# A change to a kernel

A Trainium2 kernel in raw Bass. Each change is traced through the code before it is run; then its result is given, and at the end why.

## The inputs

From the reference program:

~~~python
D_MODEL = 1024
BATCH = 1
SEQ = 512
DEPTH = 1
HEAD_DIM = 64
N_HEADS = 8
N_KV_HEADS = 2
GROUP = N_HEADS // N_KV_HEADS
WINDOW = 128
BLOCK = 128
ATTN_SCALE = HEAD_DIM ** -0.5
ATTN_WIDTH = N_HEADS * HEAD_DIM
KV_WIDTH = N_KV_HEADS * HEAD_DIM
CONV_GROUPS = 8
CONV_WIDTH = CONV_GROUPS * 64
CONV_K = 3
IN_WIDTH = ATTN_WIDTH + 2 * KV_WIDTH + 3 * CONV_WIDTH + 2 * D_MODEL
D_FF = 2816
FFN_CONV_K = 3
NORM_EPS = 1e-5
HEAD_DIM_2 = D_MODEL // 16
NSA_HEADS = 6
NSA_KV_GROUPS = 2
NSA_HPG = NSA_HEADS // NSA_KV_GROUPS
CMP_BLOCK = 32
CMP_STRIDE = 16
CMP_HIDDEN = 2 * HEAD_DIM_2
SLC_BLOCK = 64
SLC_TOPN = 16
WINDOW_2 = 512
NSA_QBLOCK = 64
FORCE_BONUS = 1000.0
NEG_BIG = -1e30
LB_FLOOR = 1e-30
SB_HEADS = 4
SB_QBLOCK = 128
HG_HEADS = 6
HG_KDIM = HEAD_DIM_2
HG_VDIM = HEAD_DIM_2
HG_CHUNK = 64
NUM_BUCKETS = 32
MAX_DISTANCE = 128
D_NSA = NSA_HEADS * HEAD_DIM_2
D_KV = NSA_KV_GROUPS * HEAD_DIM_2
D_SB = SB_HEADS * HEAD_DIM_2
D_HG = HG_HEADS * HG_VDIM
LN_EPS = 1e-5
def setup_inputs(seed=0):
    out = dict(first_inputs(seed))
    for name, value in second_inputs(seed + 1).items():
        if name != "x":
            out[name + "_2"] = value
    return out
def setup_inputs(seed=0):
    import zlib
    import numpy as np
    out = dict(_drawn_inputs(seed))
    spreads = {}
    factors = {'sinks': 8.0,
     'ffn_norm': 3.853,
     'cmp_pos_2': 8.0,
     'w_ck1_2': 5.496,
     'w_ck2_2': 5.618,
     'hg_norm_w_2': 5.923,
     'ln_b_2': 2.667,
     'rel_bias_2': 5.353}
    for name, (base, spread) in spreads.items():
        noise = np.random.default_rng([zlib.crc32(name.encode()), seed]).standard_normal(out[name].shape)
        drawn = base * np.exp(spread * noise) if base else spread * noise
        out[name] = jnp.asarray(drawn.astype(out[name].dtype))
    for name, factor in factors.items():
        out[name] = (out[name] * factor).astype(out[name].dtype)
    return out
~~~

## The kernel

This version passes the check below. Parts that the changes do not touch are left out, as marked.

~~~python
from contextlib import ExitStack
import numpy as np
import concourse.bass as bass
from concourse import mybir
F = mybir.dt.float32
FR = mybir.dt.float32r
U32 = mybir.dt.uint32
ALU = mybir.AluOpType
ACT = mybir.ActivationFunctionType
AX = mybir.AxisListType
P = 128
S = 512
D = 1024
NEG = -1e30
BIG = 3e38
NF = 22
W1 = 0
SLOT_Q = [0, 1, 2, 3]
SLOT_K = 4
SLOT_V = 5
SLOT_CONV = 6
SLOT_GATE = 18
SLOT_WOUT = 42
SLOT_FFN = 50
N_HALF = 22 + 12
# ... lines 26 to 28 left out
SLOT_WOUT2 = SLOT_B2 + N_B2
N_SLOTS = SLOT_WOUT2 + 8
PP_B = 0
PP_G1 = 34
PP_G2 = 42
PP_CW = 50
PP_FW = 62
PP_LB = 194
PP_HG = 197
PP_N = 200
C_ID = 0
C_BAND = 128
C_STRICT = 384
C_NTRI = 512
C_LEV = 640
C_ROW = 640 + 1792
C_ONE = C_ROW + 1
C_N = C_ONE + 128
LEVELS = [64, 32, 16, 8, 4, 2, 1]
R_VB = 0
R_SINK = 128
R_N = 136
SLACK = 3.0
class Queue:
    def __init__(self, sem, us, when):
        self.sem, self.count, self.items, self.seen = sem, 0, [], {}
        self.us, self.when, self.now = us, when, 0.0
    def wait(self, *toks):
        for t in toks:
            if t is None:
                continue
            if isinstance(t, dict):
                t = list(t.values())
            if isinstance(t, list):
                self.wait(*t)
                continue
            sem, value = t
            self.now = max(self.now, self.when[sem.name, value])
            if self.seen.get(sem.name, 0) < value:
                self.seen[sem.name] = value
                self.items.append(lambda e, sem=sem, value=value: e.wait_ge(sem, value))
    def do(self, fn, *waits, us=None):
        self.wait(*waits)
        self.count += 1
        self.items.append(lambda e: fn(e).then_inc(self.sem, 1))
        self.now += us or self.us
        self.when[self.sem.name, self.count] = self.now + 0.2
        return (self.sem, self.count)
    def quiet(self, fn, *waits, us=None):
        self.wait(*waits)
        self.now += us or self.us
        self.items.append(fn)
    def dma(self, out, in_, sem, value, *waits, us=4.0):
        self.wait(*waits)
        self.items.append(lambda e: e.dma_start(out, in_).then_inc(sem, 16))
        self.when[sem.name, value] = self.now + us
        return (sem, value)
    def play(self, e):
        for f in self.items:
            f(e)
class Bank:
    def __init__(self, ap):
        self.ap, self.free = ap, []
class Banks:
    def __init__(self, banks):
        self.idle = list(banks)
    def get(self):
        return self.idle.pop(0) if self.idle else None
    def give(self, bank, toks):
        bank.free = toks
        self.idle.append(bank)
def take(banks):
    yield from until(lambda: banks.idle)
    return banks.get()
def until(cond):
    while not cond():
        yield cond
def leaves(toks):
    if toks is None:
        return []
    if isinstance(toks, dict):
        toks = list(toks.values())
    if isinstance(toks, list):
        return [x for t in toks for x in leaves(t)]
    return [toks]
class Sides:
    def __init__(self, pe, others, when):
        self.pe, self.others, self.when, self.lanes = pe, others, when, []
    def add(self, makers, depth):
        self.lanes.append((list(makers), [], depth))
    def ready_at(self, need):
        if callable(need):
            return 0.0 if need() else None
        return max([self.when[s.name, v] for s, v in leaves(need)], default=0.0)
    def step(self, force=False):
# ... lines 124 to 140 left out
        return True
    def run(self, main, slack):
        before = -1.0
        for _ in main:
            stuck = self.pe.now == before
            while max(q.now for q in self.others) < self.pe.now + slack and self.step():
                stuck = False
            if stuck:
                assert self.step(True)
            before = self.pe.now
    def finish(self):
        while self.step(True):
            pass
def program(nc, wp, x, pp, cst, rows, brow, relb, oneh, w1c, w2c, posT, out, dbg=None):
    ctx = ExitStack()
    with ctx:
        def sem(name):
            return ctx.enter_context(nc.semaphore(name))
        def sb(name, shape, dt=F, c=ctx):
            return c.enter_context(nc.sbuf_tensor(name, shape, dt))
        when = {}
        pe, act, dve, pool, sp = (Queue(sem("q_" + n), us, when) for n, us in (
            ("pe", 0.12), ("act", 0.7), ("dve", 0.6), ("pool", 0.5), ("sp", 0.1)))
        NR = NH = 3
        s_w = [sem(f"s_w{i}") for i in range(NR)]
        s_par = sem("s_par")
        s_x = [sem(f"s_x{i}") for i in range(4)]
        s_misc = [sem(f"s_m{i}") for i in range(10)]
        s_out = sem("s_out")
        psum = [ctx.enter_context(nc.psum_tensor(f"ps{i}", [P, S], F)) for i in range(8)]
        banks = Banks([Bank(p) for p in psum])
        sides = Sides(pe, (act, dve), when)
# ... lines 173 to 175 left out
        XH = sb("XH", [P, 8, S], FR)
        XL = sb("XL", [P, 8, S], FR)
        H = sb("H", [P, 4, D])
        PPt = sb("PPt", [P, PP_N])
        C = sb("C", [P, C_N])
        RW = sb("RW", [P, R_N])
        st = sb("st", [P, 64])
        ID = C[:, C_ID:C_ID + 128]
        x2_dram = nc.dram_tensor("x2_dram", [S, D], F, kind="Internal").ap()
        vec_dram = nc.dram_tensor("vec_dram", [P, 6, 1024], F, kind="Internal").ap()
        t_x = []
        for t in range(4):
            t_x.append(act.dma(H[:, t, :], x[t * P:(t + 1) * P, :], s_x[t], 16))
        act.dma(C[:, :], cst, s_par, 16)
        act.dma(PPt[:, :], pp, s_par, 32)
        t_par = act.dma(RW[:, :], rows.partition_broadcast(P), s_par, 48)
        widths = [1024] * N_SLOTS
        for hf in range(2):
            for c in range(2):
# ... lines 195 to 197 left out
        t_w, t_hi, t_lo, t_used = {}, {}, {}, {}
        def load(i):
            if i < N_SLOTS:
                w = widths[i]
                t_w[i] = sp.dma(raw[i % NR][:, 0:w], wp[i, :, 0:w], s_w[i % NR], 16 * (i // NR + 1),
                                t_hi.get(i - NR), t_lo.get(i - NR))
        def split(i):
            if i < N_SLOTS and i not in t_hi:
                w = widths[i]
                r, h, lo = raw[i % NR][:, 0:w], whi[i % NH][:, 0:w], wlo[i % NH][:, 0:w]
                t_hi[i] = act.do(lambda e: e.copy(h, r), t_w[i], t_used.get(i - NH), us=1.1)
                t_lo[i] = dve.do(lambda e: e.tensor_tensor(lo, r, h.bitcast(F), ALU.subtract),
                                 t_hi[i], t_used.get(i - NH), us=1.1)
                load(i + NR)
        for i in range(NR):
            load(i)
        def slot(i):
            for j in range(i, i + NH):
                if j - NH < 0 or (j - NH) in t_used:
                    split(j)
            pe.wait(t_hi[i], t_lo[i])
            return whi[i % NH], wlo[i % NH]
        def mm3(out_, ah, al, bh, bl, start, stop_):
            pe.quiet(lambda e: e.matmul(out_, ah, bh, start=start, stop=False), us=0.21)
            pe.quiet(lambda e: e.matmul(out_, ah, bl, start=False, stop=False), us=0.21)
            return lambda e: e.matmul(out_, al, bh, start=False, stop=stop_)
        def fm(i, evac, Xh=None, Xl=None, x_tok=None, nk=8, wk=0, last=True):
            Xh, Xl = Xh or XH, Xl or XL
            b = yield from take(banks)
            wh, wl = slot(i)
            pe.wait(b.free, None if isinstance(x_tok, dict) else x_tok)
            for k in range(nk):
                if isinstance(x_tok, dict):
# ... lines 231 to 242 left out
        def tm(i0, width, nk, evac, Xh=None, Xl=None, x_tok=None, per=2):
            Xh, Xl = Xh or XH, Xl or XL
            bs = []
            for t in range(4):
                bs.append((yield from take(banks)))
            for s0 in range(0, nk, per):
                i = i0 + s0 // per
                ks = range(s0, min(s0 + per, nk))
                wh, wl = slot(i)
                for t in range(4):
                    b = bs[t]
                    if s0 == 0:
                        pe.wait(b.free)
                    for k in ks:
                        if x_tok is not None:
                            pe.wait(x_tok[k])
                        ws = slice((k - s0) * width, (k - s0 + 1) * width)
                        ts = slice(t * P, (t + 1) * P)
                        f = mm3(b.ap[:, 0:width], Xh[:, k, ts], Xl[:, k, ts], wh[:, ws], wl[:, ws],
                                k == 0, k == nk - 1)
                        if k == ks[-1]:
                            tok = pe.do(f, us=0.21 * width / 512)
                        else:
                            pe.quiet(f, us=0.21 * width / 512)
                            yield
                    if t == 3:
                        t_used[i] = tok
                    if ks[-1] == nk - 1:
                        banks.give(b, evac(t, b.ap, tok))
                    yield
        def drain(g):
            for _ in g:
                pass
        def chain(*gs):
            for g in gs:
                yield from g
        def par(col, n=1):
            return PPt[:, col:col + n]
        def split_out(src, hi, lo, *waits, scale=None, bias=None):
            if scale is not None:
                a = act.do(lambda e: e.activation(hi, src, ACT.Identity, scale=scale), *waits)
                d = dve.do(lambda e: e.scalar_tensor_tensor(lo, src, scale, hi.bitcast(F), ALU.mult, ALU.subtract), a, *waits)
            elif bias is not None:
                a = act.do(lambda e: e.activation(hi, src, ACT.Identity, bias=bias), *waits)
                d = dve.do(lambda e: e.scalar_tensor_tensor(lo, src, bias, hi.bitcast(F), ALU.add, ALU.subtract), a, *waits)
            else:
                a = act.do(lambda e: e.copy(hi, src), *waits)
                d = dve.do(lambda e: e.tensor_tensor(lo, src, hi.bitcast(F), ALU.subtract), a, *waits)
            return [a, d]
        def rms_cols(t_h, base, eps, junk):
            sq = []
            for t in range(4):
                sq.append(act.do(lambda e, t=t: e.activation(junk, H[:, t, :], ACT.Square,
                                                             accum_out=st[:, base + t:base + t + 1]),
                                 t_h[t], sq[-1] if sq else None))
            cs = slice(base, base + 4)
            e0 = dve.do(lambda e: e.tensor_scalar(st[:, cs], st[:, cs], 1.0 / D, eps, ALU.mult, ALU.add), sq)
            a = act.do(lambda e: e.activation(st[:, cs], st[:, cs], ACT.Sqrt), e0)
            return dve.do(lambda e: e.reciprocal(st[:, cs], st[:, cs]), a)
        def to_XT(src, t_src, x_free, gcol=None):
            toks = {}
            for k in range(8):
                b = banks.get()
                pe.wait(b.free, t_src)
                for t in range(4):
                    f = lambda e, b=b, k=k, t=t: e.transpose(b.ap[:, t * P:(t + 1) * P], src[:, t, k * P:(k + 1) * P], ID)
                    if t == 3:
                        tok = pe.do(f)
                    else:
                        pe.quiet(f)
                toks[k] = split_out(b.ap[:, :], XH[:, k, :], XL[:, k, :], tok, x_free,
                                    scale=None if gcol is None else par(gcol + k))
                banks.give(b, toks[k])
            return toks
        p1 = ExitStack()
        junk = sb("junk", [P, D], F, p1)
        XS = sb("XS", [P, 4, D], F, p1)
        t_r = rms_cols(t_x, 0, 1e-5, junk[:, :])
        t_xs = []
        for t in range(4):
            f = lambda e, t=t: e.tensor_scalar(XS[:, t, :], H[:, t, :], st[:, t:t + 1], None, ALU.mult)
            g = lambda e, t=t: e.activation(XS[:, t, :], H[:, t, :], ACT.Identity, scale=st[:, t:t + 1])
            t_xs.append(dve.do(f, t_r, t_x[t]) if t % 2 else act.do(g, t_r, t_x[t]))
        split(0)
        xt = to_XT(XS, [t_xs, t_par], None, PP_G1)
        t_all = [xt[k] for k in range(8)]
        p1.close()
        p1 = ExitStack()
        Q = sb("Q", [P, 4, S], F, p1)
        K = sb("K", [P, S], F, p1)
        V = sb("V", [P, 4, 128], F, p1)
        SC = sb("SC", [P, 3, 2, 256], F, p1)
        PT = sb("PT", [P, 3, 512], F, p1)
        AT = sb("AT", [P, 4, S], F, p1)
        CA = sb("CA", [P, S], F, p1)
        CB = sb("CB", [P, S], F, p1)
        CC = sb("CC", [P, S], F, p1)
        GA = sb("GA", [P, 2, 2, S], F, p1)
        small = sb("small", [P, 4, 4, 8], F, p1)
        ATH = sb("ATH", [P, 4, S], FR, p1)
        ATL = sb("ATL", [P, 4, S], FR, p1)
        CVH = sb("CVH", [P, 4, S], FR, p1)
        CVL = sb("CVL", [P, 4, S], FR, p1)
        MH = sb("MH", [P, 8, S], FR, p1)
        ML = sb("ML", [P, 8, S], FR, p1)
        nsink = small[:, 3, 3, :]
        t_old = t_all
        t_q, t_v = {}, []
        def ev_q(i):
            def f(ps, tok):
                t_q[i] = act.do(lambda e: e.activation(Q[:, i, :], ps[:, :], ACT.Identity, bias=par(PP_B + i)), tok, t_old)
                return [t_q[i]]
            return f
        def ev_k(ps, tok):
            t_q["k"] = act.do(lambda e: e.activation(K[:, :], ps[:, :], ACT.Identity, bias=par(PP_B + 4)), tok, t_old)
            return [t_q["k"]]
        def ev_v(t, ps, tok):
            t_v.append(dve.do(lambda e: e.tensor_tensor(V[:, t, :], ps[:, 0:128], RW[:, R_VB:R_VB + 128], ALU.add),
                              tok, t_par, t_old))
            return [t_v[-1]]
# ... lines 363 to 371 left out
        def attn1(qb, i):
# ... lines 373 to 395 left out
            b = yield from take(banks)
            pe.wait(b.free, a1["l"][qb, i], a1["l"][qb, i + 4])
            for j in range(2):
                for c in range(nb):
# ... lines 400 to 408 left out
            bo = a1["o"]
            pe.wait(t_c, t_v[max(qb - 1, 0):qb + 1], bo.free)
            for j in range(2):
                h = i + 4 * j
# ... lines 413 to 434 left out
            b = yield from take(banks)
            pe.wait(b.free, g)
            for k in range(4):
                t_t = pe.do(lambda e, k=k, b=b: e.transpose(b.ap[:, k * 128:(k + 1) * 128],
# ... lines 439 to 448 left out
            def ev_cc(ps, tok):
                s["cc"] = act.do(lambda e: e.activation(CA[:, :], ps[:, :], ACT.Identity, bias=par(PP_B + 10 + c)),
                                 tok, cv["a"], t_old)
                return [s["cc"]]
# ... lines 453 to 463 left out
            def ev_cb(ps, tok):
                z = dve.do(lambda e: e.scalar_tensor_tensor(CB[:, :], ps[:, :], par(PP_B + 6 + c), CC[:, :],
                                                            ALU.add, ALU.mult), tok, s["y"])
                cv["c"] = z
                t_cv.append(split_out(CB[:, :], CVH[:, c, :], CVL[:, c, :], z, t_old))
                cv["b"] = t_cv[-1]
                return [z]
            i = SLOT_CONV + 3 * c
            return chain(fm(i, ev_cc), fm(i + 1, ev_cx), fm(i + 2, ev_cb))
        sides.add([lambda qb=qb, i=i: attn1(qb, i) for qb in range(4) for i in range(4)], 3)
        sides.run(chain(*[conv_tile(c) for c in range(4)]), SLACK)
        t_m = {}
        gaf = [None, None]
        def merge_tile(n):
            u = n % 2
            s = {}
            def ev_g(j):
                def f(ps, tok):
                    s[j] = act.do(lambda e: e.activation(GA[:, u, j, :], ps[:, :], ACT.Sigmoid,
                                                         bias=par(PP_B + 18 + 8 * j + n)), tok, gaf[u], t_old)
                    return [s[j]]
                return f
            def ev_br(j):
                def f(ps, tok):
                    s[2 + j] = dve.do(lambda e: e.tensor_tensor(GA[:, u, j, :], ps[:, :], GA[:, u, j, :], ALU.mult),
                                      tok, s[j])
                    return [s[2 + j]]
                return f
            i = SLOT_GATE + 3 * n
            yield from fm(i, ev_g(0))
            yield from fm(i + 1, ev_g(1))
            yield from until(lambda: len(t_ath) == 4)
            yield from fm(i + 2, ev_br(0), ATH, ATL, t_ath, 4, 0, last=False)
            yield from fm(i + 2, ev_br(1), CVH, CVL, t_cv, 4, 4)
            a = dve.do(lambda e: e.tensor_tensor(GA[:, u, 0, :], GA[:, u, 0, :], GA[:, u, 1, :], ALU.add), s[2], s[3])
            t_m[n] = split_out(GA[:, u, 0, :], MH[:, n, :], ML[:, n, :], a, t_old)
            gaf[u] = t_m[n]
        sides.run(chain(*[merge_tile(n) for n in range(8)]), SLACK)
        t_h = {}
        def ev_wout(c):
            def f(t, ps, tok):
                cs = slice(c * 512, c * 512 + 512)
                r = dve.do(lambda e: e.tensor_tensor(H[:, t, cs], ps[:, :], H[:, t, cs], ALU.add), tok, t_x[t],
                           t_xs)
                t_h[t] = [*t_h.get(t, []), r]
                return [r]
            return f
        for c in range(2):
            drain(tm(SLOT_WOUT + 4 * c, 512, 8, ev_wout(c), MH, ML, t_m))
        t_pe_wout = t_used[SLOT_WOUT + 7]
        p1.close()
        if dbg == 1:
            sp.dma(out.rearrange("(t p) d -> p t d", p=P), H[:, :, :], s_out, 16, [t_h[t] for t in range(4)])
            sp.wait((s_out, 16))
        if dbg is None or dbg > 1:
            pv = ExitStack()
            OH = sb("OH", [32, S], F, pv)
            RB = sb("RB", [32, 6], F, pv)
            RBB = sb("RBB", [32, 6, P], F, pv)
            VE = sb("VE", [P, 6, 1024], F, pv)
            t_old = [t_pe_wout, [t_m[n] for n in range(8)]]
            act.wait(t_old)
            dve.wait(t_old)
            sp.dma(OH[:, :], oneh, s_misc[2], 16, t_old)
            t_rb = sp.dma(RB[:, :], relb, s_misc[2], 32)
            t_rbb = dve.do(lambda e: e.tensor_copy(RBB[:, :, :], RB[:, :].rearrange("b (h o) -> b h o", o=1).to_broadcast([32, 6, P])), t_rb)
            v = [dve.do(lambda e: e.memset(VE[:, :, 512:1024], NEG))]
            for h in range(6):
                bk = banks.get()
                tk = pe.do(lambda e, h=h, bk=bk: e.matmul(bk.ap[:, :], RBB[:, h, :], OH[:, :], start=True, stop=True), t_rbb, bk.free)
                v.append(act.do(lambda e, h=h, bk=bk: e.copy(VE[:, h, 0:512], bk.ap[:, :]), tk))
                banks.give(bk, [v[-1]])
            t_v = sp.dma(vec_dram, VE[:, :, :], s_misc[6], 16, v)
            p2 = ExitStack()
            junk = sb("junk2", [P, D], F, p2)
            XS2 = sb("XS2", [P, 4, D], F, p2)
            t_r = rms_cols(t_h, 4, 1e-5, junk[:, :])
            t_xs = []
            for t in range(4):
                f = lambda e, t=t: e.tensor_scalar(XS2[:, t, :], H[:, t, :], st[:, 4 + t:5 + t], None, ALU.mult)
                g = lambda e, t=t: e.activation(XS2[:, t, :], H[:, t, :], ACT.Identity, scale=st[:, 4 + t:5 + t])
                t_xs.append(dve.do(f, t_r) if t % 2 else act.do(g, t_r))
            xt = to_XT(XS2, t_xs, t_used[SLOT_GATE + 23], PP_G2)
            p2.close()
            p2 = ExitStack()
            t_old = [xt[k] for k in range(8)]
            GH = sb("GH", [P, 11, S], FR, p2)
            GL = sb("GL", [P, 11, S], FR, p2)
            UA = sb("UA", [P, 2, 2, S], F, p2)
            uf = [None, None]
            act.wait(t_old)
            dve.wait(t_old)
            g_free = [None]
            def up_tile(hf, j):
                f_ = hf * 11 + j
                u = f_ % 2
                s = {}
                def ev(g):
                    def f(ps, tok):
                        wc = PP_FW + 3 * (f_ + NF * g)
                        A = UA[:, u, g, :]
                        a = act.do(lambda e: e.activation(A, ps[:, :], ACT.Identity, scale=par(wc + 2)), tok, uf[u])
                        b = dve.do(lambda e: e.scalar_tensor_tensor(A[:, 1:S], ps[:, 0:S - 1], par(wc + 1), A[:, 1:S],
                                                                    ALU.mult, ALU.add), a)
                        c = dve.do(lambda e: e.scalar_tensor_tensor(A[:, 2:S], ps[:, 0:S - 2], par(wc), A[:, 2:S],
                                                                    ALU.mult, ALU.add), b)
                        s[g] = c
                        if g == 0:
                            s[0] = act.do(lambda e: e.activation(A, A, ACT.Silu), c)
                        return [c]
                    return f
                i = SLOT_FFN + hf * N_HALF + 2 * j
                yield from fm(i, ev(0), x_tok=xt if f_ == 0 else None)
                yield from fm(i + 1, ev(1))
                m = dve.do(lambda e: e.tensor_tensor(UA[:, u, 0, :], UA[:, u, 0, :], UA[:, u, 1, :], ALU.mult),
                           s[0], s[1])
                t_g[j] = split_out(UA[:, u, 0, :], GH[:, j, :], GL[:, j, :], m, g_free[0])
                uf[u] = t_g[j]
            for hf in range(2):
                t_g = {}
                drain(chain(*[up_tile(hf, j) for j in range(11)]))
                t_h2 = {}
                def ev_down(c):
                    def f(t, ps, tok):
                        cs = slice(c * 512, c * 512 + 512)
                        r = dve.do(lambda e: e.tensor_tensor(H[:, t, cs], ps[:, :], H[:, t, cs], ALU.add), tok, t_xs,
                                   t_h[t])
                        t_h2[t] = [*t_h2.get(t, []), r]
                        return [r]
                    return f
                for c in range(2):
                    drain(tm(SLOT_FFN + hf * N_HALF + 22 + 6 * c, 512, 11, ev_down(c), GH, GL, t_g))
                t_h = t_h2
                g_free[0] = t_used[SLOT_FFN + hf * N_HALF + 33]
            t_old = [g_free[0], [t_g[j] for j in range(11)], t_v]
            p2.close()
            pv.close()
        if dbg == 2:
            sp.dma(out.rearrange("(t p) d -> p t d", p=P), H[:, :, :], s_out, 16, [t_h[t] for t in range(4)])
            sp.wait((s_out, 16))
        if dbg is None or dbg > 2:
            p3 = ExitStack()
            act.wait(t_old)
            dve.wait(t_old)
            A = sb("A", [P, 28248], F, p3)
            sm2 = sb("sm2", [P, 320], F, p3)
            def region(at, *shape, parts=P):
                v = A[0:parts, at:at + int(np.prod(shape))]
                if len(shape) > 1:
                    names = "abcd"[:len(shape)]
                    v = v.rearrange(f"p ({' '.join(names)}) -> p {' '.join(names)}",
                                    **dict(zip(names[1:], shape[1:])))
                return v
            HI = region(0, 4, 402)
            AV = region(1608, 4, S)
            NK = region(3656, 2, S)
            NQ = region(4680, 3, S)
            M = region(6216, 6, 512)
            MC = region(9288, 6, 4, 31)
            KCT = region(10032, 31)
            VC = region(10063, 2, 64, parts=31)
            SRC = region(10200, 2, S)
            BLK = region(11224, 16, 2, 31)
            W1 = region(12216, 2048)
            W2 = region(14264, P)
            PO = region(14392, 16)
            HC = region(14424, 2, 62)
            ME = region(14560, 6, 384)
            DEP = 4
            SC2 = region(10200, DEP, S)
            PT2 = region(12248, DEP, S)
            OT = region(14296, 2, 384)
            SQ = region(15064, 2, S)
            SK = region(16088, 2, S)
            G0 = 17112
            HG = region(G0, 3, 3, S)
            G1 = G0 + 4608
            T1 = region(G1, 2, S)
            SRX = region(G1 + 1024, S)
            KL = region(G1 + 1536, 2, S)
# ... lines 644 to 646 left out
            TA = region(G1 + 3968, 2, 1280)
            SZT = region(G0, 8, S)
            SPb = region(G1, 1280)
            AA = region(G1 + 1280, 1280)
            EE = region(G1 + 2560, 2, S)
            MX = region(G1 + 3584, 2, S)
            Y = region(3656, 4, D)
            LN = region(3656 + 4096, 2, D)
            FN = region(G1, D)
            junk = region(G1 + 1024, D)
            O = H
            QU = [H[:, 2 * u:2 * u + 2, 384:640] for u in range(2)]
            t_fn = pool.dma(FN, brow[0, :].partition_broadcast(P), s_misc[0], 16, t_old)
            t_r = rms_cols(t_h, 8, 1e-5, junk)
            t_xs = []
            for t in range(4):
                t_xs.append(dve.do(lambda e, t=t: e.scalar_tensor_tensor(
                    H[:, t, :], H[:, t, :], st[:, 8 + t:9 + t], FN, ALU.mult, ALU.mult), t_r, t_fn))
            xt = to_XT(H, t_xs, t_used[SLOT_FFN + N_HALF + 21])
            t_x2 = pool.dma(x2_dram.rearrange("(t p) d -> p t d", p=P), H[:, :, :], s_misc[8], 16, t_xs)
            t_turned = [xt[k] for k in range(8)]
            LB = sm2[:, 0:3]
            OML = sm2[:, 3:6]
            LBF = sm2[:, 6:9]
            EX = sm2[:, 9:12]
            LM = sm2[:, 12:15]
            RS = sm2[:, 16:40]
            DEX = sm2[:, 40:52]
            NMn = sm2[:, 64:136]
            Ln_ = sm2[:, 136:208]
            CF = sm2[:, 208:280]
# ... lines 678 to 691 left out
            LNEXP = "natural_log_exp_and_others"
            def ev_f(i):
                def f(ps, tok):
                    u = i % 2
                    hk, hb = HG[:, i, 1, :], HG[:, i, 2, :]
                    a = act.do(lambda e: e.activation(T1[:, u, :], ps[:, :], ACT.Sigmoid), tok, t1f[u])
                    b = act.do(lambda e: e.activation(hk, ps[:, :], ACT.Sigmoid, scale=-1.0), tok)
                    t_hk[i] = dve.do(lambda e: e.tensor_scalar(hk, hk, OML[:, i:i + 1], None, ALU.mult), b, t_lb)
                    c = act.do(lambda e: e.activation(T1[:, u, :], T1[:, u, :], ACT.Ln, bias=LBF[:, i:i + 1],
                                                      scale=OML[:, i:i + 1]), a, t_lb)
                    r = []
                    for q in range(4):
                        cs = slice(q * 128, q * 128 + 128)
                        r.append(dve.do(lambda e, cs=cs: e.tensor_tensor_scan(
                            hb[:, cs], ones, T1[:, u, cs], 0.0, ALU.mult, ALU.add), c, t_one))
                    t1f[u] = t_hb[i] = r
                    return [a, b]
                return f
            def ev_copy(dst, store, key, scale=None, after=()):
                def f(ps, tok):
                    if scale is None:
                        store[key] = act.do(lambda e: e.copy(dst, ps[:, :]), tok, *after)
                    else:
                        store[key] = act.do(lambda e: e.mul(dst, ps[:, :], scale), tok, *after)
                    return [store[key]]
                return f
            def ev_b(t, ps, tok):
                g = act.do(lambda e: e.activation(HI[:, t, 384:402], ps[:, 384:402], ACT.Sigmoid), tok)
                r = act.do(lambda e: e.copy(HI[:, t, 0:384], ps[:, 0:384]), tok)
                t_hv.append(r)
                t_g.append(g)
                return [r, g]
            def ev_a(t, ps, tok):
                t_av.append(act.do(lambda e: e.copy(AV[:, t, :], ps[:, :]), tok))
                return [t_av[-1]]
            PAIRS = [(0, 1), (1, 2), (2, 3), (0, 2), (1, 3), (0, 3)]
# ... lines 728 to 730 left out
            def hgrn(p):
# ... lines 732 to 743 left out
                for j in range(2):
                    r = slice(64 * j, 64 * j + 64)
                    bk = yield from take(banks)
                    pe.wait(bk.free, t_hk[p], t_hq[p])
                    for c in range(4):
                        cs = slice(c * 128, c * 128 + 128)
# ... lines 750 to 780 left out
                def prep(n):
                    l, u = LEVELS[n], n % 2
                    bv, o_ = v(b, l), tv(u, l)
                    mid = bv[:, :, 0, l - 1:l].to_broadcast([P, S // (2 * l), l])
                    d0 = dve.do(lambda e: e.tensor_tensor(o_[:, 0], bv[:, :, 1, :], mid, ALU.subtract), t_hb[p], hg["t"][u])
                    d1 = dve.do(lambda e: e.tensor_tensor(o_[:, 1], mid, bv[:, :, 0, :], ALU.subtract), t_hb[p], hg["t"][u])
                    return act.do(lambda e: e.activation(T1[:, u, :], T1[:, u, :], ACT.Exp), d0, d1)
                def mult(n, x):
                    l, u = LEVELS[n], n % 2
                    kv, qs, ks, t_ = v(KL[:, u, :], l), v(q, l), v(kk_, l), tv(u, l)
                    m0 = [dve.do(lambda e, r=slice(64 * j, 64 * j + 64), j=j: e.tensor_tensor(
                        QU[u][r, j].rearrange("p (n l) -> p n l", l=l), qs[r, :, 1, :], t_[r, 0], ALU.mult),
                        x, hg["qu"][u], t_kl0) for j in range(2)]
                    m1 = dve.do(lambda e: e.tensor_tensor(kv[:, :, 0, :], ks[:, :, 0, :], t_[:, 1], ALU.mult),
                                x, hg["qu"][u], t_kl0)
                    hg["t"][u] = [m0, m1]
                    return [m0, m1]
# ... lines 798 to 862 left out
            STR = C[:, C_STRICT:C_STRICT + 128]
            OFF = [0, 512, 896, 1152]
# ... lines 865 to 1083 left out
            def ev_z(n):
                def f(ps, tok):
                    z = SZT[:, n, :]
                    a = act.do(lambda e: e.activation(z, ps[:, :], ACT.Silu), tok, t_ohg[n // 3])
                    act.quiet(lambda e: e.preload_act_table_set(LNEXP))
                    t_sz[n] = a
                    if n >= 5:
                        t_sz[n] = dve.do(lambda e: e.tensor_scalar(z, z, par(PP_HG + n - 5), None, ALU.mult), a)
                    return [a]
                return f
# ... lines 1094 to 1123 left out
            def note(f):
                f()
                return
                yield
# ... lines 1128 to 1132 left out
            def hg_end():
                yield from hgrn_norm()
                t_hgdone.extend([hg["ta"], hg["t"], hg["qu"], hg["dex"], hg["q1"]])
# ... lines 1136 to 1144 left out
            def z_tile(n):
                yield from until(lambda: n // 3 in t_ohg)
                yield from fm(base + B2_Z + n, ev_z(n))
# ... lines 1148 to 1160 left out
                def f(t, ps, tok):
                    hs = Y[:, t, c * 512:c * 512 + 512]
                    y = dve.do(lambda e: e.scalar_tensor_tensor(hs, hs, 2.0 ** 0.25, ps[:, :], ALU.mult, ALU.add), tok, t_Y)
                    s = dve.do(lambda e: e.bn_stats(bst[:, 12 * t + 6 * c:12 * t + 6 * c + 6], hs), y)
                    t_y[t] = [*t_y.get(t, []), y, s]
                    if c == 1:
                        m2 = mv[:, 2 * t:2 * t + 2]
                        yt = Y[:, t, :]
                        a = dve.do(lambda e: e.bn_aggr(m2, bst[:, 12 * t:12 * t + 12]), t_y[t])
                        a = dve.do(lambda e: e.tensor_scalar(m2[:, 1:2], m2[:, 1:2], 1e-5, None, ALU.add), a)
                        a = act.do(lambda e: e.activation(m2[:, 1:2], m2[:, 1:2], ACT.Sqrt), a)
                        a = dve.do(lambda e: e.reciprocal(m2[:, 1:2], m2[:, 1:2]), a)
                        a = dve.do(lambda e: e.tensor_scalar(yt, yt, m2[:, 0:1], m2[:, 1:2], ALU.subtract, ALU.mult), a)
                        a = dve.do(lambda e: e.tensor_tensor(yt, yt, LN[:, 0, :], ALU.mult), a, t_ln)
                        a = dve.do(lambda e: e.tensor_tensor(yt, yt, LN[:, 1, :], ALU.add), a)
                        sp.dma(out[t * P:(t + 1) * P, :], yt, s_out, 16 * (t + 1), a)
                    return [y]
# ... lines 1178 to 1184 left out
        def _(e):
            sp.play(e)
        @block.tensor
        def _(e):
            pe.play(e)
        @block.scalar
        def _(e):
            act.play(e)
        @block.vector
        def _(e):
            dve.play(e)
        @block.gpsimd
        def _(e):
            pool.play(e)
def constants():
# ... lines 1200 to 1206 left out
    for n, L in enumerate(LEVELS):
        t = np.arange(P).reshape(-1, 2, L)[:, 1].reshape(-1)
        same = p[:, None] // (2 * L) == t[None] // (2 * L)
        c[:, C_LEV + 256 * n:C_LEV + 256 * n + 256] = np.tile(same & ((p[:, None] // L) % 2 == 0), (1, 4))
# ... lines 1211 to 1216 left out
    oneh = np.zeros((32, S), np.float32)
    oneh[bucket, 511 - r] = 8.0
    return c, oneh
def fm_slot(w, cols):
    return w[:, cols].reshape(-1, P, len(cols)).transpose(1, 0, 2).reshape(P, -1)
def kernel(**inputs):
# ... lines 1223 to 1225 left out
    cst, oneh = constants()
# ... lines 1227 to 1235 left out
    def fms(w, t):
        slots.append(fm_slot(w, t))
    def tms(w, cols, per=2):
        b = w[:, cols].reshape(-1, P, len(cols))
        for s0 in range(0, b.shape[0], per):
            slots.append(b[s0:s0 + per].transpose(1, 0, 2).reshape(P, -1))
# ... lines 1242 to 1249 left out
        cs = ar(n * P, n * P + P)
        slots.append(np.concatenate([fm_slot(wa, cs), fm_slot(wc, cs)], axis=1))
    for c in range(2):
        tms(w_out, ar(c * 512, c * 512 + 512))
    for hf in range(2):
# ... lines 1255 to 1261 left out
    (nq, nkc, nvc, nks, nvs, nkw, nvw, ng, nz, sq, sk, sv, sz, hq, hf_, hi_, hz, _) = o
# ... lines 1263 to 1283 left out
        wp[i, :, :s.shape[1]] = s
    pp = np.zeros((P, PP_N), np.float32)
    pp[:, PP_B:PP_B + 34] = a["b_in"][0][tiles1].T
    pp[:, PP_G1:PP_G1 + 8] = a["mix_norm"][0].reshape(8, P).T
    pp[:, PP_G2:PP_G2 + 8] = a["ffn_norm"][0].reshape(8, P).T
    pp[:, PP_CW:PP_CW + 12] = a["conv_w"][0].reshape(3, 4, P).transpose(2, 1, 0).reshape(P, 12)
    pp[:, PP_FW:PP_FW + 132] = a["ffn_conv_w"][0].reshape(3, 44, P).transpose(2, 1, 0).reshape(P, 132)
    pp[:, PP_LB:PP_LB + 3] = a["hg_lb_2"][0].reshape(3, P).T
    pp[:, PP_HG:PP_HG + 3] = a["hg_norm_w_2"][0].reshape(3, P).T
    rows = np.concatenate([a["b_in"][0][640:768], a["sinks"][0]])
    brow = np.stack([a["final_norm"], a["ln_g_2"][0], a["ln_b_2"][0]])
    w1c = np.stack([a[n][0].reshape(16, P, P).transpose(1, 0, 2).reshape(P, 2048) for n in ("w_ck1_2", "w_cv1_2")])
    w2c = np.concatenate([a["w_ck2_2"][0], a["w_cv2_2"][0]], axis=1)
    posT = a["cmp_pos_2"][0].reshape(16, P).T
# ... lines 1298 to 1301 left out
    args = [nc.dram_tensor(k, v.shape, mybir.dt.from_np(v.dtype), kind="ExternalInput").ap() for k, v in arrays.items()]
    out = nc.dram_tensor("y", (S, D), F, kind="ExternalOutput").ap()
# ... lines 1304 to 1307 left out
~~~

## The check

Each version is built for the chip and then run in the instruction-level simulator with its race detector on. The run must end, and the outputs must be finite and agree with the reference within bounds. A version can fail by a data race, a semaphore race, a deadlock, NaN or inf, wrong values, a read of memory that it has not written, or a refusal by the build. The simulator fills memory that was never written with NaN and refuses most reads of bytes that still belong to an earlier tile. The race detector takes semaphore waits and drains, with what follows from them, as order. Queue order serves between TensorE's matmuls and transposes, except in the row-tile case below; on another engine it does not order a compute instruction's write after an earlier compute instruction's read, whatever the distance. It also counts as data races, when nothing orders them, two engines on one PSUM bank and 32-partition quadrant, reads included; two matmuls from different row tiles of one tiling mode into one bank and quadrant; and two Pool instructions in which different Q7 cores both read or both write the same 16 partitions, the cores being counted from each operand's start partition. A wait on an engine's compute instruction covers its earlier compute instructions. Most reads of SBUF or PSUM bytes last written under another tensor's name are refused, padding included.

## Change 1, to the kernel above

~~~diff
--- before.py
+++ after.py
@@ -29,13 +29,11 @@
 SLOT_WOUT2 = SLOT_B2 + N_B2
 N_SLOTS = SLOT_WOUT2 + 8
 PP_B = 0
-PP_G1 = 34
-PP_G2 = 42
-PP_CW = 50
-PP_FW = 62
-PP_LB = 194
-PP_HG = 197
-PP_N = 200
+PP_CW = 34
+PP_FW = 46
+PP_LB = 178
+PP_HG = 181
+PP_N = 184
 C_ID = 0
 C_BAND = 128
 C_STRICT = 384
@@ -165,7 +163,7 @@
         s_w = [sem(f"s_w{i}") for i in range(NR)]
         s_par = sem("s_par")
         s_x = [sem(f"s_x{i}") for i in range(4)]
-        s_misc = [sem(f"s_m{i}") for i in range(10)]
+        s_misc = [sem(f"s_m{i}") for i in range(13)]
         s_out = sem("s_out")
         psum = [ctx.enter_context(nc.psum_tensor(f"ps{i}", [P, S], F)) for i in range(8)]
         banks = Banks([Bank(p) for p in psum])
@@ -183,12 +181,17 @@
         ID = C[:, C_ID:C_ID + 128]
         x2_dram = nc.dram_tensor("x2_dram", [S, D], F, kind="Internal").ap()
         vec_dram = nc.dram_tensor("vec_dram", [P, 6, 1024], F, kind="Internal").ap()
-        t_x = []
-        for t in range(4):
+        p1 = ExitStack()
+        XS = sb("XS", [P, 4, D], F, p1)
+        GR = sb("GR", [P, D], F, p1)
+        t_x = [act.dma(H[:, 0, :], x[0:P, :], s_x[0], 16)]
+        t_gr = act.dma(GR[:, :], brow[3, :].partition_broadcast(P), s_misc[10], 16)
+        t_id = act.dma(ID, cst[:, C_ID:C_ID + 128], s_misc[11], 16)
+        for t in range(1, 4):
             t_x.append(act.dma(H[:, t, :], x[t * P:(t + 1) * P, :], s_x[t], 16))
-        act.dma(C[:, :], cst, s_par, 16)
-        act.dma(PPt[:, :], pp, s_par, 32)
-        t_par = act.dma(RW[:, :], rows.partition_broadcast(P), s_par, 48)
+        act.dma(PPt[:, :], pp, s_par, 16)
+        act.dma(RW[:, :], rows.partition_broadcast(P), s_par, 32)
+        t_par = act.dma(C[:, 128:], cst[:, 128:], s_par, 48)
         widths = [1024] * N_SLOTS
         for hf in range(2):
             for c in range(2):
@@ -209,8 +212,10 @@
                 t_lo[i] = dve.do(lambda e: e.tensor_tensor(lo, r, h.bitcast(F), ALU.subtract),
                                  t_hi[i], t_used.get(i - NH), us=1.1)
                 load(i + NR)
-        for i in range(NR):
-            load(i)
+        load(0)
+        sp.wait(t_x[2])
+        load(1)
+        load(2)
         def slot(i):
             for j in range(i, i + NH):
                 if j - NH < 0 or (j - NH) in t_used:
@@ -289,42 +294,56 @@
                 a = act.do(lambda e: e.copy(hi, src), *waits)
                 d = dve.do(lambda e: e.tensor_tensor(lo, src, hi.bitcast(F), ALU.subtract), a, *waits)
             return [a, d]
-        def rms_cols(t_h, base, eps, junk):
-            sq = []
+        def norm(base, eps, dst, t_g, grow):
+            sums = {}
+            def half(t, c, junk, *waits):
+                cs = slice(c * 512, c * 512 + 512)
+                at = base + 2 * t + c
+                sums[t, c] = act.do(lambda e: e.activation(junk, H[:, t, cs], ACT.Square, accum_out=st[:, at:at + 1]), *waits)
+                return sums[t, c]
+            def rest(t, *waits):
+                at = base + 2 * t
+                a, b = st[:, at:at + 1], st[:, at + 1:at + 2]
+                k = dve.do(lambda e: e.tensor_scalar(a, a, b, eps * D, ALU.add, ALU.add), sums[t, 0], sums[t, 1], us=0.1)
+                k = act.do(lambda e: e.activation(a, a, ACT.Sqrt, scale=1.0 / D), k, us=0.2)
+                k = dve.do(lambda e: e.reciprocal(a, a), k, us=0.1)
+                out_ = []
+                for c in range(2):
+                    cs = slice(c * 512, c * 512 + 512)
+                    out_.append(dve.do(lambda e, cs=cs: e.scalar_tensor_tensor(
+                        dst[:, t, cs], H[:, t, cs], a, grow[:, cs], ALU.mult, ALU.mult), k, t_g, *waits))
+                return out_
+            return half, rest
+        def turn_rows(src, t_src, x_free):
+            toks = {k: [] for k in range(8)}
             for t in range(4):
-                sq.append(act.do(lambda e, t=t: e.activation(junk, H[:, t, :], ACT.Square,
-                                                             accum_out=st[:, base + t:base + t + 1]),
-                                 t_h[t], sq[-1] if sq else None))
-            cs = slice(base, base + 4)
-            e0 = dve.do(lambda e: e.tensor_scalar(st[:, cs], st[:, cs], 1.0 / D, eps, ALU.mult, ALU.add), sq)
-            a = act.do(lambda e: e.activation(st[:, cs], st[:, cs], ACT.Sqrt), e0)
-            return dve.do(lambda e: e.reciprocal(st[:, cs], st[:, cs]), a)
-        def to_XT(src, t_src, x_free, gcol=None):
-            toks = {}
-            for k in range(8):
-                b = banks.get()
-                pe.wait(b.free, t_src)
-                for t in range(4):
-                    f = lambda e, b=b, k=k, t=t: e.transpose(b.ap[:, t * P:(t + 1) * P], src[:, t, k * P:(k + 1) * P], ID)
-                    if t == 3:
-                        tok = pe.do(f)
-                    else:
-                        pe.quiet(f)
-                toks[k] = split_out(b.ap[:, :], XH[:, k, :], XL[:, k, :], tok, x_free,
-                                    scale=None if gcol is None else par(gcol + k))
-                banks.give(b, toks[k])
+                for c in range(2):
+                    b = banks.get()
+                    pe.wait(b.free, t_src[t][c], t_id)
+                    for k in range(4):
+                        f = lambda e, b=b, k=k, t=t, c=c: e.transpose(
+                            b.ap[:, k * P:(k + 1) * P], src[:, t, (4 * c + k) * P:(4 * c + k + 1) * P], ID)
+                        if k == 3:
+                            tok = pe.do(f)
+                        else:
+                            pe.quiet(f)
+                    ts = slice(t * P, (t + 1) * P)
+                    o = split_out(b.ap[:, :].rearrange("p (k t) -> p k t", k=4), XH[:, 4 * c:4 * c + 4, ts],
+                                  XL[:, 4 * c:4 * c + 4, ts], tok, x_free)
+                    banks.give(b, o)
+                    for k in range(4 * c, 4 * c + 4):
+                        toks[k] += o
             return toks
-        p1 = ExitStack()
-        junk = sb("junk", [P, D], F, p1)
-        XS = sb("XS", [P, 4, D], F, p1)
-        t_r = rms_cols(t_x, 0, 1e-5, junk[:, :])
+        act.quiet(lambda e: e.preload_act_table_set("sqrt_and_others"))
+        n_half, n_rest = norm(0, 1e-5, XS, t_gr, GR)
         t_xs = []
         for t in range(4):
-            f = lambda e, t=t: e.tensor_scalar(XS[:, t, :], H[:, t, :], st[:, t:t + 1], None, ALU.mult)
-            g = lambda e, t=t: e.activation(XS[:, t, :], H[:, t, :], ACT.Identity, scale=st[:, t:t + 1])
-            t_xs.append(dve.do(f, t_r, t_x[t]) if t % 2 else act.do(g, t_r, t_x[t]))
-        split(0)
-        xt = to_XT(XS, [t_xs, t_par], None, PP_G1)
+            for c in range(2):
+                n_half(t, c, XS[:, t, c * 512:c * 512 + 512], t_x[t])
+            t_xs.append(n_rest(t))
+            if t == 1:
+                split(0)
+        xt = turn_rows(XS, t_xs, None)
         t_all = [xt[k] for k in range(8)]
         p1.close()
         p1 = ExitStack()
@@ -346,7 +365,7 @@
         MH = sb("MH", [P, 8, S], FR, p1)
         ML = sb("ML", [P, 8, S], FR, p1)
         nsink = small[:, 3, 3, :]
-        t_old = t_all
+        t_old = [t_all, t_par]
         t_q, t_v = {}, []
         def ev_q(i):
             def f(ps, tok):
@@ -499,61 +518,65 @@
             t_m[n] = split_out(GA[:, u, 0, :], MH[:, n, :], ML[:, n, :], a, t_old)
             gaf[u] = t_m[n]
         sides.run(chain(*[merge_tile(n) for n in range(8)]), SLACK)
-        t_h = {}
+        p1.close()
+        pv = ExitStack()
+        OH = sb("OH", [32, S], F, pv)
+        RB = sb("RB", [32, 6], F, pv)
+        RBB = sb("RBB", [32, 6, P], F, pv)
+        VE = sb("VE", [P, 6, 1024], F, pv)
+        p2 = ExitStack()
+        XS2 = sb("XS2", [P, 4, D], F, p2)
+        GR2 = sb("GR2", [P, D], F, p2)
+        t_free = [t_used[SLOT_GATE + 23], [t_m[n] for n in range(8)]]
+        t_gr = pool.dma(GR2[:, :], brow[4, :].partition_broadcast(P), s_misc[12], 16, t_free)
+        t_h, t_xs2 = {}, {}
+        n_half, n_rest = norm(8, 1e-5, XS2, t_gr, GR2)
         def ev_wout(c):
             def f(t, ps, tok):
                 cs = slice(c * 512, c * 512 + 512)
                 r = dve.do(lambda e: e.tensor_tensor(H[:, t, cs], ps[:, :], H[:, t, cs], ALU.add), tok, t_x[t],
                            t_xs)
                 t_h[t] = [*t_h.get(t, []), r]
-                return [r]
+                q = n_half(t, c, ps[:, :], r)
+                if c == 1:
+                    t_xs2[t] = n_rest(t, t_free)
+                return [r, q]
             return f
+        act.quiet(lambda e: e.preload_act_table_set("sqrt_and_others"))
         for c in range(2):
             drain(tm(SLOT_WOUT + 4 * c, 512, 8, ev_wout(c), MH, ML, t_m))
         t_pe_wout = t_used[SLOT_WOUT + 7]
-        p1.close()
         if dbg == 1:
             sp.dma(out.rearrange("(t p) d -> p t d", p=P), H[:, :, :], s_out, 16, [t_h[t] for t in range(4)])
             sp.wait((s_out, 16))
         if dbg is None or dbg > 1:
-            pv = ExitStack()
-            OH = sb("OH", [32, S], F, pv)
-            RB = sb("RB", [32, 6], F, pv)
-            RBB = sb("RBB", [32, 6, P], F, pv)
-            VE = sb("VE", [P, 6, 1024], F, pv)
-            t_old = [t_pe_wout, [t_m[n] for n in range(8)]]
-            act.wait(t_old)
-            dve.wait(t_old)
-            sp.dma(OH[:, :], oneh, s_misc[2], 16, t_old)
+            xt = turn_rows(XS2, t_xs2, t_used[SLOT_GATE + 23])
+            t_xs = [t_xs2[t] for t in range(4)]
+            sp.dma(OH[:, :], oneh, s_misc[2], 16, t_free)
             t_rb = sp.dma(RB[:, :], relb, s_misc[2], 32)
-            t_rbb = dve.do(lambda e: e.tensor_copy(RBB[:, :, :], RB[:, :].rearrange("b (h o) -> b h o", o=1).to_broadcast([32, 6, P])), t_rb)
-            v = [dve.do(lambda e: e.memset(VE[:, :, 512:1024], NEG))]
-            for h in range(6):
-                bk = banks.get()
-                tk = pe.do(lambda e, h=h, bk=bk: e.matmul(bk.ap[:, :], RBB[:, h, :], OH[:, :], start=True, stop=True), t_rbb, bk.free)
-                v.append(act.do(lambda e, h=h, bk=bk: e.copy(VE[:, h, 0:512], bk.ap[:, :]), tk))
-                banks.give(bk, [v[-1]])
-            t_v = sp.dma(vec_dram, VE[:, :, :], s_misc[6], 16, v)
-            p2 = ExitStack()
-            junk = sb("junk2", [P, D], F, p2)
-            XS2 = sb("XS2", [P, 4, D], F, p2)
-            t_r = rms_cols(t_h, 4, 1e-5, junk[:, :])
-            t_xs = []
-            for t in range(4):
-                f = lambda e, t=t: e.tensor_scalar(XS2[:, t, :], H[:, t, :], st[:, 4 + t:5 + t], None, ALU.mult)
-                g = lambda e, t=t: e.activation(XS2[:, t, :], H[:, t, :], ACT.Identity, scale=st[:, 4 + t:5 + t])
-                t_xs.append(dve.do(f, t_r) if t % 2 else act.do(g, t_r))
-            xt = to_XT(XS2, t_xs, t_used[SLOT_GATE + 23], PP_G2)
+            t_ve = []
+            def distances():
+                t_rbb = dve.do(lambda e: e.tensor_copy(RBB[:, :, :], RB[:, :].rearrange("b (h o) -> b h o", o=1).to_broadcast([32, 6, P])), t_rb, t_free)
+                t_ve.append(dve.do(lambda e: e.memset(VE[:, :, 512:1024], NEG), t_free, us=3.0))
+                for h in range(6):
+                    yield t_rbb
+                    bk = yield from take(banks)
+                    tk = pe.do(lambda e, h=h, bk=bk: e.matmul(bk.ap[:, :], RBB[:, h, :], OH[:, :], start=True, stop=True),
+                               t_rbb, bk.free, us=0.85)
+                    t_ve.append(act.do(lambda e, h=h, bk=bk: e.copy(VE[:, h, 0:512], bk.ap[:, :]), tk, t_free))
+                    banks.give(bk, [t_ve[-1]])
+                t_ve.append(sp.dma(vec_dram, VE[:, :, :], s_misc[6], 16, t_ve))
             p2.close()
             p2 = ExitStack()
-            t_old = [xt[k] for k in range(8)]
+            t_old = [t_pe_wout, [xt[k] for k in range(8)]]
             GH = sb("GH", [P, 11, S], FR, p2)
             GL = sb("GL", [P, 11, S], FR, p2)
             UA = sb("UA", [P, 2, 2, S], F, p2)
-            uf = [None, None]
-            act.wait(t_old)
-            dve.wait(t_old)
-            g_free = [None]
+            FN = sb("FN", [P, D], F, p2)
+            t_fn = pool.dma(FN[:, :], brow[0, :].partition_broadcast(P), s_misc[0], 16, t_old)
+            uf = [t_old, t_old]
+            sides.add([distances], 1)
+            g_free = [t_old]
             def up_tile(hf, j):
                 f_ = hf * 11 + j
                 u = f_ % 2
@@ -581,21 +604,30 @@
                 uf[u] = t_g[j]
             for hf in range(2):
                 t_g = {}
-                drain(chain(*[up_tile(hf, j) for j in range(11)]))
-                t_h2 = {}
+                sides.run(chain(*[up_tile(hf, j) for j in range(11)]), SLACK)
+                t_h2, t_x2s = {}, {}
+                if hf == 1:
+                    act.quiet(lambda e: e.preload_act_table_set("sqrt_and_others"))
+                    n_half, n_rest = norm(16, 1e-5, H, t_fn, FN)
                 def ev_down(c):
                     def f(t, ps, tok):
                         cs = slice(c * 512, c * 512 + 512)
                         r = dve.do(lambda e: e.tensor_tensor(H[:, t, cs], ps[:, :], H[:, t, cs], ALU.add), tok, t_xs,
                                    t_h[t])
                         t_h2[t] = [*t_h2.get(t, []), r]
-                        return [r]
+                        if hf == 0:
+                            return [r]
+                        q = n_half(t, c, ps[:, :], r)
+                        if c == 1:
+                            t_x2s[t] = n_rest(t)
+                        return [r, q]
                     return f
                 for c in range(2):
                     drain(tm(SLOT_FFN + hf * N_HALF + 22 + 6 * c, 512, 11, ev_down(c), GH, GL, t_g))
                 t_h = t_h2
                 g_free[0] = t_used[SLOT_FFN + hf * N_HALF + 33]
-            t_old = [g_free[0], [t_g[j] for j in range(11)], t_v]
+            t_v = t_ve[-1]
+            t_old = [g_free[0], [t_g[j] for j in range(11)], t_ve]
             p2.close()
             pv.close()
         if dbg == 2:
@@ -652,17 +684,10 @@
             MX = region(G1 + 3584, 2, S)
             Y = region(3656, 4, D)
             LN = region(3656 + 4096, 2, D)
-            FN = region(G1, D)
-            junk = region(G1 + 1024, D)
             O = H
             QU = [H[:, 2 * u:2 * u + 2, 384:640] for u in range(2)]
-            t_fn = pool.dma(FN, brow[0, :].partition_broadcast(P), s_misc[0], 16, t_old)
-            t_r = rms_cols(t_h, 8, 1e-5, junk)
-            t_xs = []
-            for t in range(4):
-                t_xs.append(dve.do(lambda e, t=t: e.scalar_tensor_tensor(
-                    H[:, t, :], H[:, t, :], st[:, 8 + t:9 + t], FN, ALU.mult, ALU.mult), t_r, t_fn))
-            xt = to_XT(H, t_xs, t_used[SLOT_FFN + N_HALF + 21])
+            t_xs = [t_x2s[t] for t in range(4)]
+            xt = turn_rows(H, t_xs, t_used[SLOT_FFN + N_HALF + 21])
             t_x2 = pool.dma(x2_dram.rearrange("(t p) d -> p t d", p=P), H[:, :, :], s_misc[8], 16, t_xs)
             t_turned = [xt[k] for k in range(8)]
             LB = sm2[:, 0:3]
@@ -1284,14 +1309,12 @@
         wp[i, :, :s.shape[1]] = s
     pp = np.zeros((P, PP_N), np.float32)
     pp[:, PP_B:PP_B + 34] = a["b_in"][0][tiles1].T
-    pp[:, PP_G1:PP_G1 + 8] = a["mix_norm"][0].reshape(8, P).T
-    pp[:, PP_G2:PP_G2 + 8] = a["ffn_norm"][0].reshape(8, P).T
     pp[:, PP_CW:PP_CW + 12] = a["conv_w"][0].reshape(3, 4, P).transpose(2, 1, 0).reshape(P, 12)
     pp[:, PP_FW:PP_FW + 132] = a["ffn_conv_w"][0].reshape(3, 44, P).transpose(2, 1, 0).reshape(P, 132)
     pp[:, PP_LB:PP_LB + 3] = a["hg_lb_2"][0].reshape(3, P).T
     pp[:, PP_HG:PP_HG + 3] = a["hg_norm_w_2"][0].reshape(3, P).T
     rows = np.concatenate([a["b_in"][0][640:768], a["sinks"][0]])
-    brow = np.stack([a["final_norm"], a["ln_g_2"][0], a["ln_b_2"][0]])
+    brow = np.stack([a["final_norm"], a["ln_g_2"][0], a["ln_b_2"][0], a["mix_norm"][0], a["ffn_norm"][0]])
     w1c = np.stack([a[n][0].reshape(16, P, P).transpose(1, 0, 2).reshape(P, 2048) for n in ("w_ck1_2", "w_cv1_2")])
     w2c = np.concatenate([a["w_ck2_2"][0], a["w_cv2_2"][0]], axis=1)
     posT = a["cmp_pos_2"][0].reshape(16, P).T
~~~

### Trace

1. The diff, hunk by hunk.
 - PP columns: G1 and G2 go; CW 34, FW 46, LB 178, HG 181, N 184.
 - `s_misc` grows from 10 to 13.
 - `XS` and `GR` are allocated early; new loads of `GR` (s_misc[10]) and `ID` (s_misc[11]); the `s_par` order becomes PPt, RW, C from column 128.
 - `sp.wait(t_x[2])` sits between `load(0)` and `load(1)`.
 - `norm` and `turn_rows` replace `rms_cols` and `to_XT`.
 - `t_old` gains `t_par`.
 - `p1` closes before the wout matmuls; `OH`, `RB`, `RBB`, `VE`, `XS2`, `GR2` are allocated there; `ev_wout` squares into its PSUM bank.
 - The bias table becomes side lane `distances`; `FN` moves to `p2`; `uf` and `g_free` start at `t_old`.
 - `ev_down` with hf 1 runs the third norm in place in H.
 - The old third norm goes; host `pp` and `brow` change.

2. Columns. 34+12=46, 46+132=178, 178+3=181, 181+3=184. Host writes use the same names. `brow` has five rows; row 3 is mix_norm and row 4 ffn_norm. Feature k*128+p was column k, partition p, and is now element k*128+p of a row. The values agree.

3. Parameter loads. `s_par` rises 16, 32, 48, and the printed consumers wait only for 48, the full total. The first transposes wait `t_id`, so is `C[:, 128:]` or PPt read too soon? `ev_q`, `ev_k`, `ev_cc` on ACT wait `t_old`, now holding `t_par`; `ev_v` on DVE waits `t_par`. s_misc[10], [11] and [12] each serve one DMA. The setup of `nsink` is left out, but `small` lies over old XS bytes, so `t_old` is the natural wait there. That line is unseen.

4. Weight loads. SP queue: load 0, wait s_x[2]>=16, load 1, load 2. The ACT queue issues that x DMA with no dependence on SP. `split(0)` at t=1 appends load 3, waiting t_hi[0] and t_lo[0]. `slot(0)` then splits 1 and 2, and `i not in t_hi` skips 0. No cycle arises.

5. First norm. For t=0: ACT squares H[:,0,0:512] into XS with its sum in st column 0, then the second half into column 1. DVE waits both sums and computes a+b+0.01024; ACT takes Sqrt with scale 1/1024, giving sqrt(mean+eps); DVE takes the reciprocal after waiting. The two multiplies wait `k` and `t_gr`. DVE overwrites ACT's junk in XS only after having waited both sums. The last trip t=3 uses columns 6 and 7. Lambdas capture `a`, `at`, `junk` per call, and the loop variable is bound by `cs=cs`. A [P,1] scalar beside an immediate is legal.

6. `turn_rows`, t=0, c=0: four transposes fill 512 columns of one bank after `t_src[0][0]`. `split_out` views the bank as [P,4,128] and writes XH[:,0:4,0:128]. At t=3, c=1 the target is XH[:,4:8,384:512]. Each toks[k] collects eight tokens, so a reader of k waits for all four row blocks. DVE's PSUM read follows ACT's through `a`, and the bank's free list holds both. Repeated use waits on GATE+23 or the last FFN up slot, both after PE's last XH read of the phase.

7. Does the early `p1.close()` let new tensors fall on MH or ML, still read by wout? In p1: Q 8 KiB, K 2, V 2, SC 6, PT 6, AT 8, CA/CB/CC 6, GA 8, small 0.5, ATH to CVL 32, so MH starts near 78.5 KiB. The new tensors: OH 2, RB tiny, RBB 3, VE 24, XS2 16, GR2 4, ending near 49 KiB. MH and ML bytes stay under their own name.

8. The bytes below 49 KiB belonged to attention and conv buffers, GA and ATH. `t_free` is PE at GATE+23 plus all `t_m` on ACT and DVE, later than the merge reads; the merge needs `len(t_ath) == 4`. XS2 writes pass `t_free` to `n_rest`; the GR2 DMA, OH DMA, RBB copy, memset and VE copies all list it. RB follows OH on the SP queue, which has already waited. attn1's body is partly left out.

9. `ev_wout`, t=0, c=0: DVE reads the bank and writes H (`r`); ACT then writes squares, fp32, into the same bank waiting `r`. Is that a bank collision? DVE has finished by `r`, and PE reuses the bank only after [r, q]. The Trainium skill's PSUM page permits 4-byte ScalarE writes and asks for exactly such per-bank guarding. At c=1 columns 8+2t and 9+2t are summed. The next matmul group starts with start=True, so the squares are overwritten.

10. The p2 reuse. From about 29 KiB: GH 22, GL 22, UA 8, FN 4, ending near 85 KiB, which now overlaps MH. `t_old` contains `t_pe_wout` and every xt token. FN's DMA, the first UA writes through `uf` and the GH/GL writes through `g_free[0]` wait it. The xt tokens follow PE's reads of XS2 and DVE's reads of GR2. Removing the two engine-wide waits leaves no printed writer bare.

11. `distances`. Could it be unfinished when `t_v = t_ve[-1]` is taken? It has about seven resumptions. Each up tile costs PE about 10 us (2×8×3×0.21) against roughly 5 to 6 us of ACT or DVE work, and `run` steps lanes whenever the others are below pe.now+3, over 22 tiles. The step body is left out, but the budget is ample. A yielded tuple passes `leaves`. No bank is held across a yield. OH and RB share s_misc[2], waited at 32, the total. Every wait names an already issued token, so no cycle.

12. Third norm. ACT squares each H half after `r`; DVE waits both sums before writing H in place, so ACT's reads are ordered. The H update waits `t_xs` and `t_h[t]`. FN is not listed in the final `t_old`; is it overwritten early? FN lies at A elements about 20744 to 21768, inside HG and the start of T1. Printed writers there wait for projection matmuls; PE issues those after `turn_rows`, which waited all eight DVE multiplies. That chain covers every FN read. The earlier W1 and W2 regions lie under GH and GL, covered by `g_free`.

13. st columns 16 to 23 are new. Any other user of st is left out; the printed ones do not collide. `preload_act_table_set` resembles the call in `ev_z`, and the Trainium skill's ScalarE page names `sqrt_and_others`.

14. Weighing: no printed line fails. The riskiest new access is writing tensors over closed p1 while wout still reads MH and ML; the 49 against 78.5 KiB layout closes it, and `t_pe_wout` closes the later overlap. Left-out users of st and C remain a small doubt. The forecast is a pass.

Verdict before the run: it passes the check (chance of passing: 83 in 100).

### Result

The version passed the check.

## Why change 1 passed

A near version failed with a data race:

~~~text
RaceCondition: Single-core race (core 0)
READ(PPt) without proper synchronization with prior op WRITE(PPt) that updates s_par to 16, but this READ only waited on s_par >= 0. The prior op is SDMA packets on HWDGE queue of Activation (qActDynamicHW) engines 0,1,2,3,4,5,6,7,8,9,10,11,12,13,14,15 (#6 on engine 0).
Prior Instruction I-6144 : ACT DMACopy out=[dt.float32@PPt_set:[[184, 128], [1, 184]]] in=[dt.float32@pp_set:[[184, 128], [1, 184]]] queue=qActDynamicHW mode=Copy oob_is_err=True cce_op=AluOpType.bypass single_packet=False ant_dge_precooked=True  update:S[s_par]+=16
[cut]
~~~

From that version to this one:

~~~diff
--- before.py
+++ after.py
@@ -366,5 +366,5 @@
         ML = sb("ML", [P, 8, S], FR, p1)
         nsink = small[:, 3, 3, :]
-        t_old = t_all
+        t_old = [t_all, t_par]
         t_q, t_v = {}, []
         def ev_q(i):
@@ -529,5 +529,5 @@
         GR2 = sb("GR2", [P, D], F, p2)
         t_free = [t_used[SLOT_GATE + 23], [t_m[n] for n in range(8)]]
-        t_gr = pool.dma(GR2[:, :], brow[4, :].partition_broadcast(P), s_misc[10], 32, t_free)
+        t_gr = pool.dma(GR2[:, :], brow[4, :].partition_broadcast(P), s_misc[12], 16, t_free)
         t_h, t_xs2 = {}, {}
         n_half, n_rest = norm(8, 1e-5, XS2, t_gr, GR2)
~~~

The place most easily broken is the first use of `PPt`, `RW` and the rest of `C`. In the kernel before the change, `to_XT(XS, [t_xs, t_par], None, PP_G1)` made TensorE wait `t_par` before the first transposes, so everything after them inherited the parameter loads. On TensorE the new `turn_rows` waits only `b.free`, `t_src[t][c]` and `t_id`, and `s_par` is no longer in that chain.

`t_old = [t_all, t_par]` restores it. `ev_q`, `ev_k` and `ev_cc` wait `t_old` on ACT before reading `par(...)`, and `t_par` is `s_par` at 48, the total of three loads. The near version had `t_old = t_all`. Its message says a READ of `PPt` "only waited on s_par >= 0" against I-6144, the `pp` load that brings `s_par` to 16. The reading instruction is cut off; likely it is an ACT bias read such as `ev_q`'s.

The rule, that a reader must be synchronized, directly or through a chain, with the DMA that wrote its bytes (here by a wait on `s_par`), comes from the message; the skill's DMA page says only the full increment shows that data has landed.

The near version also put the `GR2` load on `s_misc[10]` at 32, after the `GR` load's 16. The message does not mention that semaphore; what that line alone would do is not run.

On a chip. No chip run of this version is shown, and a pass in the simulator leaves that open.

The trace in hindsight. Step 3 decided it: `ev_q`, `ev_k` and `ev_cc` wait `t_old`, "now holding `t_par`", with `t_par` at 48.

Step 3 has a false reason: it says "`small` lies over old XS bytes". By the sizes in step 7, `Q` to `GA` take 46 KiB before `small`, while `XS` and `GR` end 20 KiB from the same start, so `small` lies past them; a wait for `t_par` is needed there only if the left-out setup reads `RW`.

Step 11's numbers hold: two `fm` calls of 8 k-steps and three matmuls give 48 × 0.21 = 10.08 us, and `distances` yields six times itself, besides any wait for a bank. How often the lane is resumed rests on the left-out body of `step`, so the ample budget is an estimate; the pass settles it for this build.

Steps 3, 8 and 13 leaned on left-out lines: the `nsink` setup, `attn1`, other users of `st`. Step 12 rested on printed writers only. The pass settles these doubts in the simulator.

To carry over. When a rewrite of an early stage drops a token from its wait list, look for every later reader that relied on that wait through the chain, and check that each is still ordered, directly or through a chain, behind the load's completion, for instance by a wait for its full semaphore count.
